# Two-layer trunk of gated feed-forwards, pooling and three-branch attention, final norm

A Trainium2 kernel in Tile, and a series of changes to it. Each change is traced through the code, then its result is given.

The kernel keeps 512 tokens as eight transposed [128, 512] tiles and runs two layers, each a gated feed-forward, a mixer with pooling and three attention branches, and a second feed-forward. Weights and activations are split by ScalarE and VectorE into a high and a low float32r part, and `mm3` sums three products per term in one PSUM bank. `run_steps` walks a list of fetch and run pairs and issues each weight fetch after the first three one unit ahead of its use. Tiles come from tagged pools with fixed slot counts; a tile takes its slot at its first write and gives it up after its last access. The scheduler derives the semaphores from these accesses, and `issue_after` adds order edges on one engine.

## The inputs

The reference program's inputs, by name, type and shape:

~~~text
x: float32 [1, 512, 1024]
ffn1_norm: float32 [2, 1024]
ffn1_w_gate: float32 [2, 1024, 2816]
ffn1_w_up: float32 [2, 1024, 2816]
ffn1_w_down: float32 [2, 2816, 1024]
mix_norm: float32 [2, 1024]
w_in: float32 [2, 1024, 4400]
cmp_pos: float32 [2, 32, 64]
cmp_k_w1: float32 [2, 2048, 256]
cmp_k_w2: float32 [2, 256, 64]
cmp_v_w1: float32 [2, 2048, 256]
cmp_v_w2: float32 [2, 256, 64]
pool_w: float32 [2, 4, 128, 128]
pool_scale: float32 [2, 512]
w_branch_pool: float32 [2, 512, 1024]
w_branch_nsa: float32 [2, 1024, 1024]
w_out: float32 [2, 1024, 1024]
ffn2_norm: float32 [2, 1024]
ffn2_w_gate: float32 [2, 1024, 2816]
ffn2_w_up: float32 [2, 1024, 2816]
ffn2_w_down: float32 [2, 2816, 1024]
final_norm: float32 [1024]
~~~

## The kernel

This version passes the check below.

~~~python
from contextlib import ExitStack
import numpy as np
import concourse.bacc as _bacc
import concourse.bass as bass
import concourse.tile as tile
from concourse import mybir
from concourse.bass_utils import run_bass_kernel_spmd
from concourse.masks import make_identity
F32 = mybir.dt.float32
F32R = mybir.dt.float32r
AF = mybir.ActivationFunctionType
ALU = mybir.AluOpType
AX = mybir.AxisListType
P = 128
T = 512
TB = T // P
D = 1024
ND = D // P
DEPTH = 2
NFF = 2816 // P
H = 16
G = 2
DH = 64
NCMP = 31
EPS = 1e-6
MASKED = 1e30
OFF_KC, OFF_KS, OFF_KW, OFF_GATE = 1024, 1280, 1536, 1792
OFF_POOL, OFF_GP, OFF_GA = 1840, 2352, 3376
SLOPES = [float(np.float32(2.0 ** (-(h + 1) / 2))) for h in range(H)]
BANKS = {"mm": 2, "sc": 2, "pt": 3, "pv": 1}
FF_CHUNKS = ((0, 8), (8, 8), (16, 6))
ROWS = {"ffn1_norm": 0, "mix_norm": 16, "ffn2_norm": 32, "final_norm": 48,
        "pool_scale": 56, "cmp_pos": 64}
N_ROWS = 96
def f32(ap):
    return ap.bitcast(F32)
def bc(ap, axis, n):
    return ap.unsqueeze(axis).broadcast_to(
        list(ap.shape[:axis]) + [n] + list(ap.shape[axis:])
    )
class Trunk:
    def __init__(self, ctx, tc, io):
        self.tc, self.nc, self.io = tc, tc.nc, io
        self.dx, self.first = {}, None
        self.sb = ctx.enter_context(tc.tile_pool(name="sb", bufs=1))
        self.ps = ctx.enter_context(
            tc.tile_pool(name="ps", bufs=2, space=bass.MemoryType.PSUM)
        )
        self.dr = ctx.enter_context(
            tc.tile_pool(name="dr", bufs=1, space=bass.MemoryType.DRAM)
        )
    def unit(self, tag, bufs, dt=F32, name=None, shape=(P, T)):
        return self.sb.tile(list(shape), dt, tag=tag, bufs=bufs, name=name or tag)
    def whole(self, shape, name, bufs=1):
        n = int(np.prod(shape[1:]))
        t = self.unit(name, bufs, F32, name, (P, -(-n // 64) * 64))[:, :n]
        return t if len(shape) == 2 else t.rearrange("p (a b) -> p a b", a=shape[1])
    def s(self, name="s"):
        return self.unit("s", 5, F32, name)
    def pr(self, name="pr"):
        return self.unit("pr", 5, F32R, name)
    def big(self, dt, name):
        return self.unit("A", 3, dt, name, (P, 8, T))
    def sm(self, w, name="sm"):
        return self.unit("sm", 12, F32, name, (P, w))
    def bank(self, tag):
        return self.ps.tile([P, T], F32, tag=tag, bufs=BANKS[tag], name="ps_" + tag)
    def load(self, src, kt, cols):
        if self.first is not None:
            v, self.first = self.first, None
            return v
        raw = self.unit("wr", 3, F32, "wr", (P, 2048))
        v = raw[:, : kt * cols].rearrange("p (k c) -> p k c", k=kt)
        self.nc.sync.dma_start(v, src.rearrange("(k p) c -> p k c", p=P))
        return v
    def wsplit(self, v):
        a, b = v.shape[1], v.shape[2]
        out = []
        for nm in ("wh", "wl"):
            t = self.unit("w", 6, F32R, nm, (P, 1024))
            out.append(t[:, : a * b].rearrange("p (a b) -> p a b", a=a))
        hi, lo = out
        self.split(hi, lo, v)
        return hi, lo
    def split(self, hi, lo, src):
        self.nc.scalar.activation(hi, src, AF.Copy)
        self.nc.vector.tensor_sub(lo, src, f32(hi))
    def mm3(self, out, terms, first=True, last=True):
        n = len(terms)
        for i, (lh, ll, rh, rl) in enumerate(terms):
            self.nc.tensor.matmul(out, lh, rh, start=first and i == 0, stop=False)
            self.nc.tensor.matmul(out, lh, rl, start=False, stop=False)
            self.nc.tensor.matmul(out, ll, rh, start=False,
                                  stop=last and i == n - 1)
    def proj(self, tag, w, act):
        out = self.bank(tag)
        hi, lo = w
        self.mm3(
            out,
            [(hi[:, k], lo[:, k], act[k][0], act[k][1]) for k in range(hi.shape[1])],
        )
        return out
    def constants(self):
        nc, io = self.nc, self.io
        const = self.whole
        self.ident = const((P, P), "ident")
        make_identity(nc, self.ident)
        self.ones = const((P, P), "ones")
        nc.vector.memset(self.ones, 1.0)
        small = const((P, 64), "small")
        self.mhalf, self.qcol, self.block = (small[:, a:b] for a, b in ((0, 4), (4, 12), (12, 14)))
        nc.vector.memset(self.mhalf, -0.5)
        self.cols = const((P, N_ROWS), "cols")
    def load_columns(self, names):
        nc, io = self.nc, self.io
        rows = self.s("rows")[:, :P]
        r0 = min(ROWS[nm] for nm in names)
        n = 0
        for nm in names:
            src = io[nm]
            if nm == "cmp_pos":
                src = src.rearrange("l (a b) c -> (l a) (b c)", b=2)
            elif nm == "final_norm":
                src = src.rearrange("(k c) -> k c", c=P)
            else:
                src = src.rearrange("l (k c) -> (l k) c", c=P)
            r = ROWS[nm] - r0
            n = max(n, r + src.shape[0])
            nc.scalar.dma_start(rows[r : r + src.shape[0]], src)
        pt = self.bank("pv")
        nc.tensor.transpose(pt[:, :n], rows[:n], self.ident[:n, :n])
        nc.vector.tensor_copy(self.cols[:, r0 : r0 + n], pt[:, :n])
    def constants2(self):
        nc = self.nc
        const = self.whole
        self.dist = const((P, T), "dist")
        nc.gpsimd.iota(self.dist, pattern=[[-1, T]], base=384, channel_multiplier=1,
                       allow_small_or_imprecise_dtypes=True)
        nc.gpsimd.affine_select(out=self.dist, in_=self.dist, pattern=[[-1, T]],
                                compare_op=ALU.is_ge, fill=MASKED, base=384,
                                channel_multiplier=1)
        self.distc = const((P, T), "distc")
        for j in range(4):
            sl = self.distc[32 * j : 32 * j + 32]
            nc.gpsimd.iota(sl, pattern=[[1, T]], base=-31, channel_multiplier=-16,
                           allow_small_or_imprecise_dtypes=True)
            nc.gpsimd.affine_select(out=sl, in_=sl, pattern=[[1, T]],
                                    compare_op=ALU.is_ge, fill=MASKED, base=-31,
                                    channel_multiplier=-16)
        for h in range(H):
            e = h % 2
            nc.gpsimd.memset(self.qcol[e * DH : e * DH + DH, h // 2 : h // 2 + 1],
                             -(DH ** -0.5) / SLOPES[h])
        nc.gpsimd.memset(self.block, 0.0)
        for j in range(4):
            nc.gpsimd.memset(self.block[32 * j : 32 * j + 32, j % 2 : j % 2 + 1], 1.0)
        self.ramp = const((P, 4, 16), "ramp")
        for g in range(4):
            for t in range(2 << g):
                nc.gpsimd.memset(self.ramp[:, g, t : t + 1],
                                 float(np.float32((2 << g) / (t + 1))))
    def gain(self, x, col):
        g = self.cols[:, col : col + 1]
        hi = self.unit("xg", 16, F32R, "xh")
        lo = self.unit("xg", 16, F32R, "xl")
        self.gained = (
            self.nc.scalar.activation(hi, x, AF.Copy, scale=g),
            self.nc.vector.scalar_tensor_tensor(lo, x, g, f32(hi), ALU.mult, ALU.subtract),
        )
        return hi, lo
    def norm_piece(self, d, x, row, split=True):
        nc = self.nc
        if d == 0:
            self.xnext = []
        if split:
            self.xnext.append(self.gain(x, row + d))
        if d == 0:
            self.acc = self.s("acc")
            nc.scalar.activation(self.acc, x, AF.Square)
        else:
            sq = self.s("sq")
            nc.scalar.activation(sq, x, AF.Square)
            nc.vector.tensor_add(self.acc, self.acc, sq)
        if d == ND - 1:
            self.xg, self.inv = self.xnext, None
    def stats(self):
        nc = self.nc
        st = self.bank("pv")
        for tb in range(TB):
            nc.tensor.matmul(st[:, 2 * tb : 2 * tb + 2], self.acc[:, tb * P : tb * P + P],
                             self.ones[:, :2], start=True, stop=True)
        self.inv_rms(st[:, : 2 * TB : 2])
        R = self.inv_rms_rows() if self.xg else None
        self.inv = (self.inv[0], R)
    @property
    def R(self):
        if self.inv is None:
            self.stats()
        return self.inv[1]
    @property
    def rcol(self):
        if self.inv is None:
            self.stats()
        return self.inv[0]
    def inv_rms(self, sums):
        v = self.sm(TB, "v")
        self.nc.vector.tensor_scalar(v, sums, 1.0 / D, EPS, ALU.mult, ALU.add)
        rcol = self.whole((P, TB), "rcol", 2)
        self.nc.gpsimd.tensor_tensor(rcol, v, self.mhalf, op=ALU.pow)
        self.inv = (rcol, None)
    def inv_rms_rows(self):
        nc = self.nc
        dg = self.s("dg").rearrange("p (b c) -> p b c", b=TB)
        nc.vector.tensor_mul(dg, bc(self.ident, 1, TB), bc(self.rcol, 2, P))
        rp = self.bank("pv")
        nc.tensor.matmul(rp, self.ones, dg.rearrange("p b c -> p (b c)"), start=True, stop=True)
        R = self.unit("R", 1, F32, "R")
        nc.vector.tensor_copy(R, rp)
        return R
    def run_steps(self, steps, nxt=0):
        fetches = [i for i, (f, _) in enumerate(steps) if f]
        for i, (_, run) in enumerate(steps):
            while nxt < len(fetches) and (nxt == 0 or fetches[nxt - 1] <= i):
                steps[fetches[nxt]][0]()
                nxt += 1
            run()
    def units(self, src, n, kt, cols, cut, use, rows=False, pre=None):
        steps = []
        per = (kt if rows else cols) // cut
        for b in range(n):
            box = {}
            for u in range(per):
                def fetch(b=b, u=u, box=box):
                    if u == 0:
                        box["raw"] = self.load(src(b), kt, cols)
                    raw, sl = box["raw"], slice(u * cut, u * cut + cut)
                    box[u] = self.wsplit(raw[:, sl] if rows else raw[:, :, sl])
                    if pre:
                        pre(b * per + u)
                def run(b=b, u=u, box=box):
                    use(b * per + u, box.pop(u))
                steps.append((fetch, run))
        return steps
    def ffn(self, wg, wu, wd, on_x):
        nc = self.nc
        steps = []
        for ci, (f0, nf) in enumerate(FF_CHUNKS):
            last = ci == len(FF_CHUNKS) - 1
            st = {"act": []}
            def cols(w, f0=f0):
                return lambda b: w[:, f0 * P + b * 256 : f0 * P + b * 256 + 256]
            def gate(i, w, st=st):
                g = self.proj("sc", w, self.xg)
                z = st[i] = self.s("z")
                nc.vector.tensor_mul(z, g, self.R)
                nc.scalar.activation(z, z, AF.Silu)
            def up(i, w, st=st):
                up = self.proj("pt", w, self.xg)
                if i % 4 == 0:
                    st["t"] = self.big(F32R, "act")
                z, u = st.pop(i), self.s("u")
                nc.vector.tensor_mul(u, up, self.R)
                nc.vector.tensor_mul(u, u, z)
                hi, lo = st["t"][:, i % 4], st["t"][:, 4 + i % 4]
                self.split(hi, lo, u)
                st["act"].append((hi, lo))
            def down(d, w, st=st, last=last):
                o = self.proj("mm", w, st["act"])
                x = self.x[d]
                nc.vector.scalar_tensor_tensor(x, o, 0.5, x, ALU.mult, ALU.add)
                if last:
                    on_x(d, x)
            g = self.units(cols(wg), nf // 2, 8, 256, P, gate)
            u = self.units(cols(wu), nf // 2, 8, 256, P, up)
            for i in range(0, nf, 2):
                steps += g[i : i + 2] + u[i : i + 2]
            steps += self.units(
                lambda b, f0=f0, nf=nf: wd[f0 * P : (f0 + nf) * P, b * 256 : b * 256 + 256],
                4, nf, 256, P, down)
        return steps
    def key_cmp_in(self, j, w):
        p = self.proj("mm", w, self.xg)
        xt = self.unit("pc", 2, F32, "Xc").rearrange("p (g t) -> p g t", g=G)
        for g in range(G):
            for par in range(2):
                rows = slice(g * DH, g * DH + DH)
                self.nc.vector.tensor_mul(xt[par * DH : par * DH + DH, g],
                                          p[rows, par::2], self.R[rows, par::2])
        self.Xc[j] = xt
    def keys(self, br, w):
        nc = self.nc
        p = self.proj("mm", w, self.xg)
        kk = self.s("kk")
        nc.vector.tensor_mul(kk, p, self.R)
        for g in range(G):
            same = slice(g * DH, g * DH + DH)
            other = slice(DH - g * DH, 2 * DH - g * DH)
            src, hi, lo = kk[same], self.KH[g], self.KL[g]
            nc.scalar.activation(hi[same, br], src, AF.Copy)
            nc.vector.tensor_sub(lo[same, br], src, f32(hi[same, br]))
            nc.scalar.activation(hi[other, br], src, AF.Copy)
            nc.vector.tensor_sub(lo[other, br], src, f32(hi[same, br]))
    def values(self, tb):
        nc = self.nc
        p = self.bank("mm")
        blk = slice(tb * P, tb * P + P)
        self.mm3(p[:, :304], [(xh[:, blk], xl[:, blk], self.wvh[:, k, :304],
                               self.wvl[:, k, :304]) for k, (xh, xl) in enumerate(self.xg)])
        pv = p[:, :256].rearrange("p (a c) -> p a c", a=4)
        r = self.rcol[:, tb : tb + 1]
        nc.scalar.activation(self.V[:, tb, :, 0], pv, AF.Copy, scale=r)
        nc.vector.scalar_tensor_tensor(self.V[:, tb, :, 1], pv, r,
                                       f32(self.V[:, tb, :, 0]), ALU.mult, ALU.subtract)
        nc.scalar.activation(self.gates[:, tb], p[:, 256:304], AF.Sigmoid, scale=r)
    def key_value_steps(self, l):
        nc = self.nc
        w_in = self.io["w_in"][l]
        self.Xc = [None, None]
        box = {}
        def fetch_kv(br):
            off = (OFF_KS, OFF_KW)[br]
            if br == 0:
                self.wvh, self.wvl = self.big(F32R, "wvh"), self.big(F32R, "wvl")
            raw = self.load(w_in[:, off : off + 256], 8, 256)
            box[br] = self.wsplit(raw[:, :, :P])
            c = slice(br * P, br * P + P)
            self.split(self.wvh[:, :, c], self.wvl[:, :, c], raw[:, :, P:])
            if br == 1:
                gr = self.s("gr")[:, : 8 * 48].rearrange("p (k c) -> p k c", k=8)
                nc.sync.dma_start(
                    gr, w_in[:, OFF_GATE : OFF_GATE + 48].rearrange("(k p) c -> p k c", p=P))
                self.split(self.wvh[:, :, 256:304], self.wvl[:, :, 256:304], gr)
        def run_kv(br):
            if br == 0:
                self.KH = [self.unit("K", 4, F32R, "KH", (P, 2, T)) for _ in range(G)]
                self.KL = [self.unit("K", 4, F32R, "KL", (P, 2, T)) for _ in range(G)]
            self.keys(br, box.pop(br))
        def run_v(tb):
            if tb == 0:
                self.V = self.unit("V", 1, F32R, "V", (P, TB, 4, 2, DH))
                self.gates = self.unit("gates", 1, F32, "gates", (P, TB, 48))
            self.values(tb)
        steps = self.units(lambda b: w_in[:, OFF_KC : OFF_KC + 256], 1, 8, 256, P, self.key_cmp_in)
        steps += [(lambda br=br: fetch_kv(br), lambda br=br: run_kv(br)) for br in range(2)]
        steps += [(None, lambda tb=tb: run_v(tb)) for tb in range(TB)]
        return steps
    def compress_steps(self, l, which):
        nc, io = self.nc, self.io
        w1 = io[("cmp_k_w1", "cmp_v_w1")[which]][l]
        w2 = io[("cmp_k_w2", "cmp_v_w2")[which]][l]
        pos = self.cols[:, ROWS["cmp_pos"] + 16 * l : ROWS["cmp_pos"] + 16 * l + 16]
        st = {}
        def blocks(i):
            X = self.Xc[which]
            bl = self.s("bl")[:, :256].rearrange("p (k m) -> p k m", k=4)
            nc.vector.memset(bl[:, :, 62:], 0.0)
            b4 = bl[:, :, :62].rearrange("p k (g n) -> p k g n", g=G)
            for g in range(G):
                src = bass.AP(tensor=X.tensor, offset=X[:, g, 4 * i : 4 * i + 1].offset,
                              ap=[list(X.ap[0]), [1, 4], [8, NCMP]])
                nc.vector.tensor_add(b4[:, :, g], src, bc(pos[:, 4 * i : 4 * i + 4], 2, NCMP))
            hl = self.pr("blk").rearrange("p (k r m) -> p k r m", k=4, r=2)
            self.split(hl[:, :, 0], hl[:, :, 1], bl)
            st[i] = hl.rearrange("p k r m -> p k (r m)")
        def use(i, w):
            if i == 0:
                st["hid"] = self.bank("sc")
            bl = st.pop(i)
            for k in range(4):
                for part in range(2):
                    nc.tensor.matmul(st["hid"][:, :256], bl[:, k], w[part][:, k],
                                     start=i + k + part == 0, stop=i == 3 and k == 3 and part == 1)
        steps = self.units(lambda b: w1[b * 1024 : b * 1024 + 1024], 2, 8, 256, 4, use, rows=True,
                           pre=blocks)
        steps.append((None, lambda: self.compress_out(w2, st["hid"], which)))
        return steps
    def compress_out(self, w2, hid, which):
        nc = self.nc
        hs = self.s("hs")[:62, :256]
        nc.scalar.activation(hs, hid[64:126, :256], AF.Copy)
        nc.vector.tensor_add(hs, hid[:62, :256], hs)
        nc.scalar.activation(hs, hs, AF.Gelu_apprx_tanh)
        tp = self.bank("pt")
        for c in range(2):
            nc.tensor.transpose(tp[:, c * 62 : c * 62 + 62], hs[:, c * P : c * P + P],
                                self.ident[:62, :62])
        w2r = self.s("w2r")[:, :128].rearrange("p (c d) -> p c d", c=2)
        nc.sync.dma_start(w2r, w2.rearrange("(c p) d -> p c d", p=P))
        w2h, w2l = self.pr("w2h"), self.pr("w2l")
        if which == 0:
            hh, hl = self.pr("hh")[:, :124], self.pr("hl")[:, :124]
            self.split(hh, hl, tp[:, :124])
            w2h, w2l = (w[:, :256].rearrange("p (c r d) -> p c r d", c=2, r=2)
                        for w in (w2h, w2l))
            self.split(w2h, w2l, bc(w2r, 2, 2))
            kp = self.bank("pv")
            self.mm3(kp[:, :62], [
                (w2h[:, c].rearrange("p r d -> p (r d)"), w2l[:, c].rearrange("p r d -> p (r d)"),
                 hh[:, c * 62 : c * 62 + 62], hl[:, c * 62 : c * 62 + 62]) for c in range(2)])
            self.Kc = []
            for g in range(G):
                kc = self.unit("Kc", 2, F32R, "Kc", (P, 2, 224))
                nc.gpsimd.memset(f32(kc), 0.0)
                self.split(kc[:, 0, 96:127], kc[:, 1, 96:127], kp[:, g * NCMP : g * NCMP + NCMP])
                self.Kc.append(kc)
            return
        hh, hl = (self.pr(n).rearrange("p (a j n) -> p a j n", a=4, j=4) for n in ("hh", "hl"))
        nc.gpsimd.memset(f32(hh), 0.0)
        nc.gpsimd.memset(f32(hl), 0.0)
        src = bc(tp[:, :124].rearrange("p (a n) -> p a n", a=4), 2, 4)
        for a in range(4):
            self.split(hh[:, a, :, :NCMP], hl[:, a, :, :NCMP], src[:, a])
        w2h, w2l = (w[:, :128].rearrange("p (c d) -> p c d", c=2) for w in (w2h, w2l))
        self.split(w2h, w2l, w2r)
        self.Vc = []
        for g in range(G):
            vp = self.bank("pv")
            self.mm3(vp[:, :DH], [
                (hh[:, 2 * c + g].rearrange("p j n -> p (j n)"),
                 hl[:, 2 * c + g].rearrange("p j n -> p (j n)"), w2h[:, c], w2l[:, c])
                for c in range(2)])
            vm = self.s("vm")[:, :128].rearrange("p (j d) -> p j d", j=2)
            nc.vector.tensor_mul(vm, bc(vp[:, :DH], 1, 2), bc(self.block, 2, DH))
            vc = self.unit("Vc", 2, F32R, "Vc", (P, 2, 2, DH))
            self.split(vc[:, :, 0], vc[:, :, 1], vm)
            self.Vc.append(vc)
    def pool_weights(self, l):
        nc = self.nc
        pw = self.s("pw").rearrange("p (g c) -> p g c", g=4)
        nc.sync.dma_start(pw, self.io["pool_w"][l].rearrange("g c d -> c g d"))
        self.pwh, self.pwl = (self.wvh[:, i : i + 4, 384:] for i in (0, 4))
        self.split(self.pwh, self.pwl, pw)
        self.mixed = self.big(F32R, "mixed")
    def pool_unit(self, l, g, w):
        nc = self.nc
        if g == 0:
            self.pool_weights(l)
        p = self.proj("mm", w, self.xg)
        u = self.s("u")
        nc.vector.tensor_mul(u, p, self.R)
        a = u
        for st in range(g + 1):
            sh = 1 << st
            b = self.s("win")
            nc.vector.tensor_copy(b[:, :sh], a[:, :sh])
            nc.vector.tensor_add(b[:, sh:], a[:, sh:], a[:, : T - sh])
            a = b
        n = 2 << g
        nc.vector.tensor_mul(a[:, :n], a[:, :n], self.ramp[:, g, :n])
        nc.vector.scalar_tensor_tensor(a, a, 1.0 / n, u, ALU.mult, ALU.subtract)
        dh, dl = self.pr("dh"), self.pr("dl")
        self.split(dh, dl, a)
        self.delta[g] = (dh, dl)
    def pool_mix(self, l, g):
        nc = self.nc
        dh, dl = self.delta.pop(g)
        p = self.bank("mm")
        self.mm3(p, [(self.pwh[:, g], self.pwl[:, g], dh, dl)])
        sc = self.cols[:, ROWS["pool_scale"] + 4 * l + g : ROWS["pool_scale"] + 4 * l + g + 1]
        hi, lo = self.mixed[:, g], self.mixed[:, 4 + g]
        nc.scalar.activation(hi, p, AF.Copy, scale=sc)
        nc.vector.scalar_tensor_tensor(lo, p, sc, f32(hi), ALU.mult, ALU.subtract)
    def query_unit(self, m, w):
        nc = self.nc
        p = self.proj("mm", w, self.xg)
        qn = self.s("qn")
        nc.vector.scalar_tensor_tensor(qn, p, self.qcol[:, m : m + 1], self.R, ALU.mult, ALU.mult)
        for e in range(2):
            q = self.unit("x", 8, F32R, "q")
            me, other = slice(e * DH, e * DH + DH), slice(DH - e * DH, 2 * DH - e * DH)
            nc.scalar.activation(q[me], qn[me], AF.Copy)
            nc.vector.tensor_sub(q[other], qn[me], f32(q[me]))
            self.qs[2 * m + e] = q
    def cmp_probs(self, qd):
        nc = self.nc
        kc = self.Kc[qd // 2]
        sp = self.bank("sc")
        for j in range(4):
            for part in range(2):
                nc.tensor.matmul(sp, kc[:, part, 96 - 32 * j : 224 - 32 * j], self.qs[4 * qd + j],
                                 start=j + part == 0, stop=j == 3 and part == 1)
        st = self.s("st")
        nc.vector.tensor_add(st, sp, self.distc)
        tp = self.bank("pt")
        for qb in range(TB):
            nc.tensor.transpose(tp[:, qb * P : qb * P + P], st[:, qb * P : qb * P + P], self.ident)
        t3 = tp.rearrange("p (a n) -> p a n", n=32)
        m = self.sm(16, "mc")
        nc.vector.tensor_reduce(m, t3, axis=AX.X, op=ALU.min)
        nc.vector.tensor_scalar(m, m, 1e20, None, ALU.min)
        e = self.s("ec")
        e3 = e.rearrange("p (a n) -> p a n", n=32)
        nc.vector.tensor_sub(e3, t3, bc(m, 2, 32))
        for j in range(4):
            ej = e3[:, j::4]
            nc.scalar.activation(ej, ej, AF.Exp, scale=-SLOPES[4 * qd + j])
        c = self.sm(16, "cc")
        nc.vector.tensor_reduce(c, e3, axis=AX.X, op=ALU.add)
        nc.vector.tensor_scalar(c, c, 1e-30, None, ALU.max)
        nc.vector.reciprocal(c, c)
        c3 = c.rearrange("p (b j) -> p b j", j=4)
        nc.vector.tensor_mul(c3, c3, self.gates[:, :, 12 * qd : 12 * qd + 12 : 3])
        nc.gpsimd.tensor_mul(e3, e3, bc(c, 2, 32))
        tp = self.bank("pt")
        for qb in range(TB):
            nc.tensor.transpose(tp[:, qb * P : qb * P + P], e[:, qb * P : qb * P + P], self.ident)
        self.pc[qd] = []
        for e in range(2):
            pc = self.unit("pc", 2, F32R, "pc")
            me, other = slice(e * DH, e * DH + DH), slice(DH - e * DH, 2 * DH - e * DH)
            nc.scalar.activation(pc[me], tp[me], AF.Copy)
            nc.vector.tensor_sub(pc[other], tp[me], f32(pc[me]))
            self.pc[qd].append(pc)
    def head_probs(self, h):
        nc = self.nc
        g, q = h // 8, self.qs.pop(h)
        m, c = self.sm(8, "m"), self.sm(8, "c")
        probs = self.probs[h] = {}
        def slot():
            i = self.tpos % 16
            self.tpos += 1
            return self.tbuf[i // 8][:, i % 8]
        def softmax_num(t, sp, i, nk):
            nc.vector.tensor_tensor_reduce(t, sp, self.dist[:, T - nk :], SLOPES[h], 3e38,
                                           ALU.add, ALU.min, m[:, i : i + 1])
            nc.scalar.activation(t, t, AF.Exp, scale=-1.0, bias=m[:, i : i + 1],
                                 accum_out=c[:, i : i + 1])
        for qb in range(TB):
            nk = P * (qb + 1)
            qq = q[:, qb * P : qb * P + P]
            if qb < 2:
                sp = self.bank("sc")[:, : 2 * nk]
                for i, K in enumerate((self.KH[g], self.KL[g])):
                    nc.tensor.matmul(sp, qq, K[:, :, :nk], start=i == 0, stop=i == 1)
                t2 = slot()[:, : 2 * nk].rearrange("p (r k) -> p r k", r=2)
                s2 = sp.rearrange("p (r k) -> p r k", r=2)
                for br in range(2):
                    softmax_num(t2[:, br], s2[:, br], 2 * qb + br, nk)
                    probs[qb, br] = t2[:, br]
            else:
                for br in range(2):
                    sp = self.bank("sc")[:, :nk]
                    for i, K in enumerate((self.KH[g], self.KL[g])):
                        nc.tensor.matmul(sp, qq, K[:, br, :nk], start=i == 0, stop=i == 1)
                    t = slot()[:, :nk]
                    softmax_num(t, sp, 2 * qb + br, nk)
                    probs[qb, br] = t
            ci = c[:, 2 * qb : 2 * qb + 2]
            nc.vector.reciprocal(ci, ci)
            nc.vector.tensor_mul(ci, ci, self.gates[:, qb, 3 * h + 1 : 3 * h + 3])
            for br in range(2):
                t = probs[qb, br]
                nc.vector.tensor_scalar(t, t, ci[:, br : br + 1], None, ALU.mult)
    def head_out(self, h):
        nc = self.nc
        g, probs = h // 8, self.probs.pop(h)
        ops = []
        for br in range(2):
            for kbs in ((0,), (1,), (2, 3)):
                tp = self.bank("pt")
                w, place = 0, []
                for kb in kbs:
                    place.append((kb, w))
                    for qb in range(kb, TB):
                        nc.tensor.transpose(tp[:, w : w + P],
                                            probs[qb, br][:, kb * P : kb * P + P], self.ident)
                        w += P
                ph, pl = self.pr("ph"), self.pr("pl")
                self.split(ph[:, :w], pl[:, :w], tp[:, :w])
                for kb, w0 in place:
                    n = T - kb * P
                    for pp in (ph, pl):
                        ops.append((self.V[:, kb, 2 * br + g].rearrange("p a d -> p (a d)"),
                                    pp[:, w0 : w0 + n], n))
        ops.append((self.Vc[g][:, h % 2].rearrange("p a d -> p (a d)"),
                    self.pc[h // 4][h % 4 // 2], T))
        out = self.bank("pv")
        for i, (lhsT, rhs, n) in enumerate(ops):
            nc.tensor.matmul(out[:, T - n :], lhsT, rhs, start=i == 0, stop=i == len(ops) - 1)
        tmp = self.s("otmp")
        nc.scalar.activation(tmp[:DH], out[DH:], AF.Copy)
        r = (h % 2) * DH
        nc.vector.tensor_add(self.o[r : r + DH, h // 2], out[:DH], tmp[:DH])
    def mixer(self, l, on_x):
        nc, io = self.nc, self.io
        w_in = io["w_in"][l]
        def scratch(name):
            return self.dr.tile([ND, P, T], F32, tag=f"{name}{l}", name=f"{name}{l}")
        dx, dP, dB, dA = (scratch(n) for n in ("dx", "dP", "dB", "dA"))
        self.dx[l] = dx
        self.qs, self.pc, self.probs, self.delta = {}, {}, {}, {}
        def win(off):
            return lambda b: w_in[:, off + b * 256 : off + b * 256 + 256]
        def gate_to(dst):
            def use(d, w):
                p = self.proj("mm", w, self.xg)
                z = self.s("z")
                nc.vector.tensor_mul(z, p, self.R)
                nc.sync.dma_start(dst[d], z)
            return use
        def branch_pool(i, w):
            mixed = [(self.mixed[:, g], self.mixed[:, 4 + g]) for g in range(4)]
            for j in range(2):
                c = slice(j * P, j * P + P)
                p = self.proj("mm", (w[0][:, :, c], w[1][:, :, c]), mixed)
                z = self.s("bp")
                nc.scalar.activation(z, p, AF.Copy)
                nc.sync.dma_start(dB[2 * i + j], z)
        def pairs(off, use):
            return self.units(win(off), 4, 8, 256, P, use)
        q = pairs(0, self.query_unit)
        gp, ga = pairs(OFF_GP, gate_to(dP)), pairs(OFF_GA, gate_to(dA))
        u = self.units(win(OFF_POOL), 2, 8, 256, P, lambda g, w: self.pool_unit(l, g, w))
        bp = self.units(lambda b: io["w_branch_pool"][l][:, b * T : b * T + T], 2, 4, T, 256,
                        branch_pool)
        steps = self.key_value_steps(l)
        ck, cv = self.compress_steps(l, 0), self.compress_steps(l, 1)
        mix = [(None, lambda g=g: self.pool_mix(l, g)) for g in range(4)]
        steps += [ck[0], u[0], ck[1], u[1], ck[2], mix[0], u[2], ck[3], mix[1], u[3], cv[0],
                  mix[2], q[0], cv[1], ck[4], mix[3], q[1], cv[2], bp[0], cv[3], bp[1], cv[4],
                  bp[2]]
        def start():
            self.tbuf, self.tpos = [self.big(F32, "tbuf") for _ in range(2)], 0
            self.o = self.big(F32, "o")
        steps += [bp[3], (None, start)]
        fill = [gp[0:1] + q[2:3], gp[1:2] + q[3:4], gp[2:3], gp[3:4],
                gp[4:5] + q[4:5], gp[5:6] + q[5:6], gp[6:7], gp[7:8],
                ga[0:1] + q[6:7], ga[1:2] + q[7:8], ga[2:3], ga[3:4],
                ga[4:5], ga[5:6], ga[6:7], ga[7:8]]
        for h in range(H):
            if h % 4 == 0:
                steps.append((None, lambda h=h: self.cmp_probs(h // 4)))
            steps.append((None, lambda h=h: self.head_probs(h)))
            if h:
                steps.append((None, lambda h=h: self.head_out(h - 1)))
            steps += fill[h]
        steps.append((None, lambda: self.head_out(H - 1)))
        oh, merged, streams, nx = [], [], {}, [None] * ND
        box = {}
        def split_out():
            for k in range(ND):
                hi, lo = self.unit("xg", 16, F32R, "oh"), self.unit("xg", 16, F32R, "ol")
                self.split(hi, lo, self.o[:, k])
                oh.append((hi, lo))
            box["mh"], box["ml"] = self.big(F32R, "mh"), self.big(F32R, "ml")
        steps.append((None, split_out))
        def pre_nsa(d):
            tiles = [self.s(n) for n in ("sA", "sP", "bP")]
            for t, src in zip(tiles, (dA, dP, dB)):
                nc.sync.dma_start(t, src[d])
            for t in tiles[:2]:
                nc.scalar.activation(t, t, AF.Sigmoid)
            nc.gpsimd.tensor_mul(tiles[2], tiles[2], tiles[1])
            streams[d] = tiles
        def branch_nsa(d, w):
            p = self.proj("mm", w, oh)
            sA, _, mP = streams.pop(d)
            nc.vector.tensor_mul(sA, p, sA)
            nc.vector.tensor_add(sA, sA, mP)
            hi, lo = box["mh"][:, d], box["ml"][:, d]
            self.split(hi, lo, sA)
            merged.append((hi, lo))
        def pre_out(d):
            nx[d] = self.unit("x", 8, F32, "x")
            nc.sync.dma_start(nx[d], dx[d])
        def out(d, w):
            p = self.proj("mm", w, merged)
            nc.vector.tensor_add(nx[d], p, nx[d])
            on_x(d, nx[d])
            if d == ND - 1:
                self.x = nx
        def cols(name):
            return lambda b: io[name][l][:, b * 256 : b * 256 + 256]
        steps += self.units(cols("w_branch_nsa"), 4, 8, 256, P, branch_nsa, pre=pre_nsa)
        steps += self.units(cols("w_out"), 4, 8, 256, P, out, pre=pre_out)
        return steps
    def run(self):
        nc, io = self.nc, self.io
        xin = self.big(F32, "xin").rearrange("p k t -> p (k t)").rearrange(
            "p (b c) -> p b c", b=TB)
        self.constants()
        self.load_columns(["ffn1_norm"])
        steps = self.steps()
        for i in range(4):
            nc.sync.dma_start(
                xin[:, :, i * 256 : i * 256 + 256],
                io["x"][0, :, i * 256 : i * 256 + 256].rearrange("(b p) c -> p b c", p=P),
            )
        self.first = self.unit("wr", 3, F32, "wr", (P, 2048)).rearrange("p (k c) -> p k c", k=8)
        for c in (slice(0, P), slice(P, 2 * P)):
            nc.sync.dma_start(self.first[:, :, c],
                              io["ffn1_w_gate"][0][:, c].rearrange("(k p) c -> p k c", p=P))
        self.x, self.xg = [self.unit("x", 8, F32, "x") for _ in range(ND)], []
        tps = []
        for d in range(ND):
            tp = self.bank(("mm", "sc", "pt", "mm", "sc", "pt", "pt", "pv")[d])
            for tb in range(TB):
                nc.tensor.transpose(tp[:, tb * P : tb * P + P],
                                    xin[:, tb, d * P : d * P + P], self.ident)
            self.xg.append(self.gain(tp, ROWS["ffn1_norm"] + d))
            tps.append(tp)
            if d == 5:
                with self.tc.issue_after(self.gained[0].ins), \
                        self.tc.issue_after(self.gained[1].ins):
                    steps[0][0]()
                    nc.vector.tensor_copy(self.x[1], tps[1])
        ms = self.sm(TB, "ms")
        sq = self.big(F32, "sq").rearrange("p k t -> p (k t)")[:, :D]
        with self.tc.issue_after(self.gained[0].ins), self.tc.issue_after(self.gained[1].ins):
            for d in (4, 0, 2, 7, 3, 5, 6):
                if d in (4, 7):
                    nc.scalar.activation(self.x[d], tps[d], AF.Copy)
                else:
                    nc.vector.tensor_copy(self.x[d], tps[d])
            steps[1][0]()
            for tb in range(TB):
                nc.scalar.activation(sq, xin[:, tb], AF.Square, accum_out=ms[:, tb : tb + 1])
            steps[2][0]()
        self.inv_rms(ms)
        self.inv = (self.inv[0], self.inv_rms_rows())
        self.load_columns(["mix_norm", "ffn2_norm", "final_norm", "pool_scale", "cmp_pos"])
        self.constants2()
        self.run_steps(steps, 3)
        self.stats()
        for d in range(ND):
            g = ROWS["final_norm"] + d
            nc.vector.tensor_scalar(self.x[d], self.x[d], self.cols[:, g : g + 1], None, ALU.mult)
        ot = [self.big(F32, "ot").rearrange("p k t -> p (k t)") for _ in range(2)]
        for tb in range(TB):
            row = ot[tb // 2][:, (tb % 2) * D : (tb % 2) * D + D]
            r = self.rcol[:, tb : tb + 1]
            for i in range(2):
                tp = self.bank(("mm", "sc", "pt", "mm", "sc", "pt", "pt", "mm")[2 * tb + i])
                for j in range(4):
                    nc.tensor.transpose(tp[:, j * P : j * P + P],
                                        self.x[4 * i + j][:, tb * P : tb * P + P], self.ident)
                dst = row[:, i * T : i * T + T]
                if i == 0:
                    nc.scalar.activation(dst, tp, AF.Copy, scale=r)
                else:
                    nc.vector.tensor_scalar(dst, tp, r, None, ALU.mult)
                nc.sync.dma_start(io["out"][0, tb * P : tb * P + P, i * T : i * T + T], dst)
    def steps(self):
        io = self.io
        steps = []
        for l in range(DEPTH):
            final = l == DEPTH - 1
            def to_mix(d, x, l=l):
                self.norm_piece(d, x, ROWS["mix_norm"] + 8 * l)
                self.nc.sync.dma_start(self.dx[l][d], x)
            def to_ffn2(d, x, l=l):
                self.norm_piece(d, x, ROWS["ffn2_norm"] + 8 * l)
            def to_next(d, x, l=l, final=final):
                self.norm_piece(d, x, ROWS["ffn1_norm"] + 8 * (l + 1), split=not final)
            f1, f2 = ([io[f"{n}_w_{m}"][l] for m in ("gate", "up", "down")]
                      for n in ("ffn1", "ffn2"))
            steps += self.ffn(*f1, to_mix) + self.mixer(l, to_ffn2) + self.ffn(*f2, to_next)
        return steps
def trunk(tc, io):
    with ExitStack() as ctx:
        Trunk(ctx, tc, io).run()
def kernel(**inputs):
    arrays = {n: np.ascontiguousarray(a) for n, a in inputs.items()}
    nc = _bacc.Bacc("TRN2", target_bir_lowering=False, num_devices=1)
    io = {
        n: nc.dram_tensor(f"in_{n}_dram", a.shape, mybir.dt.from_np(a.dtype),
                          kind="ExternalInput").ap()
        for n, a in arrays.items()
    }
    io["out"] = nc.dram_tensor("out_0_dram", arrays["x"].shape,
                               mybir.dt.from_np(arrays["x"].dtype), kind="ExternalOutput").ap()
    with tile.TileContext(nc) as tc:
        trunk(tc, io)
    r = run_bass_kernel_spmd(nc, [{f"in_{n}_dram": a for n, a in arrays.items()}], core_ids=[0])
    return r.results[0]["out_0_dram"]
~~~

## The check

Each version is built for the chip and then run in the instruction-level simulator with its race detector on. The run must end, and the outputs must be finite and agree with the reference within bounds. A version can fail by a data race (a PSUM bank conflict among them), a semaphore race, a deadlock, NaN or inf, wrong values, a read of memory that it has not written, or a refusal by the build. The simulator fills memory that was never written with NaN and refuses most reads of bytes that still belong to an earlier tile. Tile gives a tile its slot at its first write; tiles of one tag take their slots in the order in which the code first writes them, while other ready work may be reordered; a deadlock over slots is found when the kernel is built.

## Change 1, to the kernel above

~~~diff
--- before.py
+++ after.py
@@ -41,7 +41,7 @@
 class Trunk:
     def __init__(self, ctx, tc, io):
         self.tc, self.nc, self.io = tc, tc.nc, io
-        self.dx, self.first = {}, None
+        self.dx, self.first, self.done, self.hi_first = {}, None, None, 0
         self.sb = ctx.enter_context(tc.tile_pool(name="sb", bufs=1))
         self.ps = ctx.enter_context(
             tc.tile_pool(name="ps", bufs=2, space=bass.MemoryType.PSUM)
@@ -81,6 +81,7 @@
             out.append(t[:, : a * b].rearrange("p (a b) -> p a b", a=a))
         hi, lo = out
         self.split(hi, lo, v)
+        self.fresh = hi, lo
         return hi, lo
     def split(self, hi, lo, src):
         self.nc.scalar.activation(hi, src, AF.Copy)
@@ -90,11 +91,23 @@
         for i, (lh, ll, rh, rl) in enumerate(terms):
             self.nc.tensor.matmul(out, lh, rh, start=first and i == 0, stop=False)
             self.nc.tensor.matmul(out, lh, rl, start=False, stop=False)
-            self.nc.tensor.matmul(out, ll, rh, start=False,
-                                  stop=last and i == n - 1)
+            end = self.nc.tensor.matmul(out, ll, rh, start=False,
+                                        stop=last and i == n - 1)
+        return end
     def proj(self, tag, w, act):
+        if self.done is not None:
+            out, self.done = self.done, None
+            return out
         out = self.bank(tag)
         hi, lo = w
+        if self.hi_first:
+            self.hi_first -= 1
+            n = len(act)
+            ops = [(hi[:, k], a) for k in range(n) for a in act[k]]
+            ops += [(lo[:, k], act[k][0]) for k in range(n)]
+            for i, (a, b) in enumerate(ops):
+                self.nc.tensor.matmul(out, a, b, start=i == 0, stop=i == 3 * n - 1)
+            return out
         self.mm3(
             out,
             [(hi[:, k], lo[:, k], act[k][0], act[k][1]) for k in range(hi.shape[1])],
@@ -111,7 +124,15 @@
         self.mhalf, self.qcol, self.block = (small[:, a:b] for a, b in ((0, 4), (4, 12), (12, 14)))
         nc.vector.memset(self.mhalf, -0.5)
         self.cols = const((P, N_ROWS), "cols")
-    def load_columns(self, names):
+    def keep_busy(self, out, n, after=None):
+        for i in range(n):
+            with ExitStack() as ctx:
+                if after is not None:
+                    ctx.enter_context(self.tc.issue_after(after.ins))
+                nxt = self.nc.tensor.transpose(out[:, :P], self.ones, self.ident)
+            after = nxt
+        return after
+    def load_columns(self, names, busy=None):
         nc, io = self.nc, self.io
         rows = self.s("rows")[:, :P]
         r0 = min(ROWS[nm] for nm in names)
@@ -127,6 +148,8 @@
             r = ROWS[nm] - r0
             n = max(n, r + src.shape[0])
             nc.scalar.dma_start(rows[r : r + src.shape[0]], src)
+        if busy is not None:
+            self.keep_busy(busy, 7)
         pt = self.bank("pv")
         nc.tensor.transpose(pt[:, :n], rows[:n], self.ident[:n, :n])
         nc.vector.tensor_copy(self.cols[:, r0 : r0 + n], pt[:, :n])
@@ -679,40 +702,59 @@
         xin = self.big(F32, "xin").rearrange("p k t -> p (k t)").rearrange(
             "p (b c) -> p b c", b=TB)
         self.constants()
-        self.load_columns(["ffn1_norm"])
+        out = self.bank("sc")
+        self.load_columns(["ffn1_norm"], out)
+        self.keep_busy(out, 5)
         steps = self.steps()
+        self.first = self.unit("wr", 3, F32, "wr", (P, 2048)).rearrange("p (k c) -> p k c", k=8)
+        def first_weights(c):
+            nc.sync.dma_start(self.first[:, :, c],
+                              io["ffn1_w_gate"][0][:, c].rearrange("(k p) c -> p k c", p=P))
         for i in range(4):
             nc.sync.dma_start(
                 xin[:, :, i * 256 : i * 256 + 256],
                 io["x"][0, :, i * 256 : i * 256 + 256].rearrange("(b p) c -> p b c", p=P),
             )
-        self.first = self.unit("wr", 3, F32, "wr", (P, 2048)).rearrange("p (k c) -> p k c", k=8)
-        for c in (slice(0, P), slice(P, 2 * P)):
-            nc.sync.dma_start(self.first[:, :, c],
-                              io["ffn1_w_gate"][0][:, c].rearrange("(k p) c -> p k c", p=P))
+            if i == 0:
+                first_weights(slice(0, P))
+        first_weights(slice(P, 2 * P))
         self.x, self.xg = [self.unit("x", 8, F32, "x") for _ in range(ND)], []
-        tps = []
-        for d in range(ND):
-            tp = self.bank(("mm", "sc", "pt", "mm", "sc", "pt", "pt", "pv")[d])
+        w0, tps = [], []
+        def turn(d):
+            tp = self.bank(("mm", "sc", "pt", "mm", "pt", "pt", "pv", "mm")[d])
             for tb in range(TB):
-                nc.tensor.transpose(tp[:, tb * P : tb * P + P],
-                                    xin[:, tb, d * P : d * P + P], self.ident)
+                last = nc.tensor.transpose(tp[:, tb * P : tb * P + P],
+                                           xin[:, tb, d * P : d * P + P], self.ident)
             self.xg.append(self.gain(tp, ROWS["ffn1_norm"] + d))
             tps.append(tp)
-            if d == 5:
-                with self.tc.issue_after(self.gained[0].ins), \
-                        self.tc.issue_after(self.gained[1].ins):
-                    steps[0][0]()
-                    nc.vector.tensor_copy(self.x[1], tps[1])
+            return last
+        def first_unit(d):
+            (hi, lo), (xh, xl) = w0[0], self.xg[d]
+            return self.mm3(out, [(hi[:, d], lo[:, d], xh, xl)], d == 0, d == ND - 1)
+        turn(0)
+        last = turn(1)
+        with self.tc.issue_after(self.gained[0].ins), self.tc.issue_after(self.gained[1].ins):
+            steps[0][0]()
+            w0.append(self.fresh)
+            nc.scalar.activation(self.x[0], tps[0], AF.Copy)
+        last = self.keep_busy(out, 16, last)
+        for ts, us in (((), (0,)), ((2, 3), (1,)), ((4, 5), (2, 3)), ((6, 7), (4, 5, 6, 7))):
+            for use, ds in ((turn, ts), (first_unit, us)):
+                for d in ds:
+                    with self.tc.issue_after(last.ins):
+                        nxt = use(d)
+                    last = nxt
+        self.done, self.hi_first = out, 1
         ms = self.sm(TB, "ms")
         sq = self.big(F32, "sq").rearrange("p k t -> p (k t)")[:, :D]
         with self.tc.issue_after(self.gained[0].ins), self.tc.issue_after(self.gained[1].ins):
-            for d in (4, 0, 2, 7, 3, 5, 6):
-                if d in (4, 7):
+            nc.vector.tensor_copy(self.x[1], tps[1])
+            steps[1][0]()
+            for d in (2, 3, 4, 5, 6, 7):
+                if d in (2, 6):
                     nc.scalar.activation(self.x[d], tps[d], AF.Copy)
                 else:
                     nc.vector.tensor_copy(self.x[d], tps[d])
-            steps[1][0]()
             for tb in range(TB):
                 nc.scalar.activation(sq, xin[:, tb], AF.Square, accum_out=ms[:, tb : tb + 1])
             steps[2][0]()
~~~

The change interleaves the first gate unit's matmuls with the input transposes, adds filler transposes through `keep_busy`, and has `proj` return the finished bank once and then run one high-part-first product. Two things are to be checked: whether the `mm` bank that `turn(7)` writes is released by reads that need nothing after it, and whether `out` starts its sum afresh after the filler transposes.

`BANKS` gives `mm` two slots, and `turn` takes that tag for units 0, 3 and 7. Bank `tps[0]` has three readers: the two instructions of `gain` in `turn(0)`, and `nc.scalar.activation(self.x[0], tps[0], AF.Copy)`. That copy is written after `turn(1)`, in an `issue_after` block whose `gained` pair belongs to `turn(1)`, and `self.x[0]` takes the first of eight `x` slots. The three reads need only units 0 and 1, so this bank frees for `turn(7)` while `tps[3]` still waits for its later copy.

The fillers, 7 + 5 + 16 transposes, write `out[:, :P]`. `first_unit(0)` passes `d == 0` as `first`, so its first matmul has `start=True` and covers 128 partitions and 512 columns. The Trainium skill's page "PSUM — Partial Sum Buffer" says that such a matmul clears the written-bits of the whole bank and overwrites. The other 23 products carry `start=False` and add; the interleaved `turn` transposes write other banks. `proj` then hands `out` to `gate` once, and the next call sums its own 24 products.

Verdict: it passes the check.

Result: the version passed the check.

## Change 2, to the kernel above

~~~diff
--- before.py
+++ after.py
@@ -109,6 +109,7 @@
         nc.vector.memset(self.ones, 1.0)
         small = const((P, 64), "small")
         self.mhalf, self.qcol, self.block = (small[:, a:b] for a, b in ((0, 4), (4, 12), (12, 14)))
+        self.ramp = [small[:, a : a + (2 << g)] for g, a in enumerate((16, 18, 22, 30))]
         nc.vector.memset(self.mhalf, -0.5)
         self.cols = const((P, N_ROWS), "cols")
     def load_columns(self, names):
@@ -154,10 +155,9 @@
         nc.gpsimd.memset(self.block, 0.0)
         for j in range(4):
             nc.gpsimd.memset(self.block[32 * j : 32 * j + 32, j % 2 : j % 2 + 1], 1.0)
-        self.ramp = const((P, 4, 16), "ramp")
         for g in range(4):
             for t in range(2 << g):
-                nc.gpsimd.memset(self.ramp[:, g, t : t + 1],
+                nc.gpsimd.memset(self.ramp[g][:, t : t + 1],
                                  float(np.float32((2 << g) / (t + 1))))
     def gain(self, x, col):
         g = self.cols[:, col : col + 1]
@@ -361,6 +361,9 @@
                 nc.vector.tensor_add(b4[:, :, g], src, bc(pos[:, 4 * i : 4 * i + 4], 2, NCMP))
             hl = self.pr("blk").rearrange("p (k r m) -> p k r m", k=4, r=2)
             self.split(hl[:, :, 0], hl[:, :, 1], bl)
+            if i == 1:
+                st["w2r"] = self.whole((P, 2, DH), "w2r")
+                nc.sync.dma_start(st["w2r"], w2.rearrange("(c p) d -> p c d", p=P))
             st[i] = hl.rearrange("p k r m -> p k (r m)")
         def use(i, w):
             if i == 0:
@@ -372,9 +375,9 @@
                                      start=i + k + part == 0, stop=i == 3 and k == 3 and part == 1)
         steps = self.units(lambda b: w1[b * 1024 : b * 1024 + 1024], 2, 8, 256, 4, use, rows=True,
                            pre=blocks)
-        steps.append((None, lambda: self.compress_out(w2, st["hid"], which)))
+        steps.append((None, lambda: self.compress_out(st["w2r"], st["hid"], which)))
         return steps
-    def compress_out(self, w2, hid, which):
+    def compress_out(self, w2r, hid, which):
         nc = self.nc
         hs = self.s("hs")[:62, :256]
         nc.scalar.activation(hs, hid[64:126, :256], AF.Copy)
@@ -384,8 +387,6 @@
         for c in range(2):
             nc.tensor.transpose(tp[:, c * 62 : c * 62 + 62], hs[:, c * P : c * P + P],
                                 self.ident[:62, :62])
-        w2r = self.s("w2r")[:, :128].rearrange("p (c d) -> p c d", c=2)
-        nc.sync.dma_start(w2r, w2.rearrange("(c p) d -> p c d", p=P))
         w2h, w2l = self.pr("w2h"), self.pr("w2l")
         if which == 0:
             hh, hl = self.pr("hh")[:, :124], self.pr("hl")[:, :124]
@@ -446,7 +447,7 @@
             nc.vector.tensor_add(b[:, sh:], a[:, sh:], a[:, : T - sh])
             a = b
         n = 2 << g
-        nc.vector.tensor_mul(a[:, :n], a[:, :n], self.ramp[:, g, :n])
+        nc.vector.tensor_mul(a[:, :n], a[:, :n], self.ramp[g])
         nc.vector.scalar_tensor_tensor(a, a, 1.0 / n, u, ALU.mult, ALU.subtract)
         dh, dl = self.pr("dh"), self.pr("dl")
         self.split(dh, dl, a)
@@ -617,7 +618,7 @@
         ck, cv = self.compress_steps(l, 0), self.compress_steps(l, 1)
         mix = [(None, lambda g=g: self.pool_mix(l, g)) for g in range(4)]
         steps += [ck[0], u[0], ck[1], u[1], ck[2], mix[0], u[2], ck[3], mix[1], u[3], cv[0],
-                  mix[2], q[0], cv[1], ck[4], mix[3], q[1], cv[2], bp[0], cv[3], bp[1], cv[4],
+                  mix[2], q[0], cv[1], ck[4], q[1], mix[3], cv[2], bp[0], cv[3], bp[1], cv[4],
                   bp[2]]
         def start():
             self.tbuf, self.tpos = [self.big(F32, "tbuf") for _ in range(2)], 0
@@ -645,13 +646,17 @@
             box["mh"], box["ml"] = self.big(F32R, "mh"), self.big(F32R, "ml")
         steps.append((None, split_out))
         def pre_nsa(d):
-            tiles = [self.s(n) for n in ("sA", "sP", "bP")]
+            tiles = [self.s("sA")] + [self.unit("pr", 5, F32, n) for n in ("sP", "bP")]
             for t, src in zip(tiles, (dA, dP, dB)):
                 nc.sync.dma_start(t, src[d])
             for t in tiles[:2]:
                 nc.scalar.activation(t, t, AF.Sigmoid)
             nc.gpsimd.tensor_mul(tiles[2], tiles[2], tiles[1])
             streams[d] = tiles
+        def pre_nsa2(d):
+            for i in ((0, 1) if d == 0 else (d + 1,)):
+                if i < ND:
+                    pre_nsa(i)
         def branch_nsa(d, w):
             p = self.proj("mm", w, oh)
             sA, _, mP = streams.pop(d)
@@ -671,7 +676,7 @@
                 self.x = nx
         def cols(name):
             return lambda b: io[name][l][:, b * 256 : b * 256 + 256]
-        steps += self.units(cols("w_branch_nsa"), 4, 8, 256, P, branch_nsa, pre=pre_nsa)
+        steps += self.units(cols("w_branch_nsa"), 4, 8, 256, P, branch_nsa, pre=pre_nsa2)
         steps += self.units(cols("w_out"), 4, 8, 256, P, out, pre=pre_out)
         return steps
     def run(self):
~~~

The change moves `ramp` into `small`, loads `w2r` early into its own tile, runs `q[1]` before `mix[3]`, and fetches the `pre_nsa` streams one unit further ahead. Two things are to be checked: whether the single `w2r` slot passes from one `compress_out` to the next `blocks(1)` without a cycle, and whether the five `pr` slots suffice for the tiles held across `mix[3]` and `pre_nsa2`.

`w2r` has one slot, and each `compress_steps` call has its own `st`. `run_steps` fetches one unit ahead, so the `blocks(1)` load for `cv[1]` is written in step `q[0]`, before `ck[4]` reads the earlier tile in `self.split(w2h, w2l, bc(w2r, 2, 2))`. The load waits for those two reads. They need `hid` and slots of other tags; the second load's first reader is `cv[4]`. The slot passes on without a circle.

Entering `ck[4]`, group 3's `dh` and `dl` hold two `pr` slots; `hh`, `hl` and `w2h` make five, and `w2l` waits. `mix[3]` releases `dh` and `dl`. It needs an `mm` bank, behind that of `q[1]`, which ends when `qn` is written to an `s` tile. Neither needs `w2l`, so this ready work goes first.

`pre_nsa2(0)` writes four `pr` tiles, but each `sP` ends at the GpSimd product. Two `bP` remain, leaving three slots for the `ph`, `pl` pairs of `head_out(15)`. `pre_nsa2(1)` then reaches four: `bP` 0 to 2 and one `sP`.

Verdict: it passes the check.

Result: the version passed the check.

## Change 3, to the kernel above

~~~diff
--- before.py
+++ after.py
@@ -707,11 +707,13 @@
         ms = self.sm(TB, "ms")
         sq = self.big(F32, "sq").rearrange("p k t -> p (k t)")[:, :D]
         with self.tc.issue_after(self.gained[0].ins), self.tc.issue_after(self.gained[1].ins):
-            for d in (4, 0, 2, 7, 3, 5, 6):
-                if d in (4, 7):
-                    nc.scalar.activation(self.x[d], tps[d], AF.Copy)
+            for d, tp in enumerate(tps):
+                xt = self.unit("x", 8, F32, "x")
+                if d in (1, 4, 7):
+                    nc.scalar.activation(xt, tp, AF.Copy)
                 else:
-                    nc.vector.tensor_copy(self.x[d], tps[d])
+                    nc.vector.tensor_copy(xt, tp)
+                self.x.append(xt)
             steps[1][0]()
             for tb in range(TB):
                 nc.scalar.activation(sq, xin[:, tb], AF.Square, accum_out=ms[:, tb : tb + 1])
~~~

The change replaces the copies of `tps` into `self.x` with a loop over all eight banks that allocates a new `x` tile for each and appends it to `self.x`. Two things are to be checked: whether each `self.x[d]` that `down` reads is a tile that a copy has filled, and whether the eight `x` slots cover every `x` tile live at once.

`self.x` still begins as `[self.unit("x", 8, F32, "x") for _ in range(ND)]`, eight tiles without a slot. At `d == 5` the copy of `tps[1]` writes `self.x[1]`. The new loop fills eight further tiles and calls `self.x.append(xt)`, so these stand at indices 8 to 15. `down` runs for `d` from 0 to 7 and takes `x = self.x[d]`; for `d` of 0 that is a tile of the first eight which no copy has filled.

The tag has eight slots. `self.x[1]` keeps one past `down(0)`, since `down(1)` reads it; the eight appended tiles pass through the other seven, since each ends with the copy that fills it. Every slot has then been occupied.

The first write of `self.x[0]` is `nc.vector.scalar_tensor_tensor(x, o, 0.5, x, ALU.mult, ALU.add)` in `down(0)`, which also takes `x` as its input. The tile receives its slot at this very instruction, and the input is read before any result lands. Those bytes still belong to an appended tile, so the simulator refuses the read; the residual sum has no input of its own.

Verdict: it reads memory that it has not written, or goes out of bounds.

Result: the version read memory that it had not written, or went out of bounds.

~~~text
RuntimeError: Attempt to read data for sbuf tensor x_94 (id: 13) accessed memory that's potentially conflicting with
  - x_181 (line 53, 
~~~

## Change 4, to the kernel above

~~~diff
--- before.py
+++ after.py
@@ -41,7 +41,7 @@
 class Trunk:
     def __init__(self, ctx, tc, io):
         self.tc, self.nc, self.io = tc, tc.nc, io
-        self.dx, self.first = {}, None
+        self.dx = {}
         self.sb = ctx.enter_context(tc.tile_pool(name="sb", bufs=1))
         self.ps = ctx.enter_context(
             tc.tile_pool(name="ps", bufs=2, space=bass.MemoryType.PSUM)
@@ -66,9 +66,6 @@
     def bank(self, tag):
         return self.ps.tile([P, T], F32, tag=tag, bufs=BANKS[tag], name="ps_" + tag)
     def load(self, src, kt, cols):
-        if self.first is not None:
-            v, self.first = self.first, None
-            return v
         raw = self.unit("wr", 3, F32, "wr", (P, 2048))
         v = raw[:, : kt * cols].rearrange("p (k c) -> p k c", k=kt)
         self.nc.sync.dma_start(v, src.rearrange("(k p) c -> p k c", p=P))
@@ -686,11 +683,9 @@
                 xin[:, :, i * 256 : i * 256 + 256],
                 io["x"][0, :, i * 256 : i * 256 + 256].rearrange("(b p) c -> p b c", p=P),
             )
-        self.first = self.unit("wr", 3, F32, "wr", (P, 2048)).rearrange("p (k c) -> p k c", k=8)
-        for c in (slice(0, P), slice(P, 2 * P)):
-            nc.sync.dma_start(self.first[:, :, c],
-                              io["ffn1_w_gate"][0][:, c].rearrange("(k p) c -> p k c", p=P))
-        self.x, self.xg = [self.unit("x", 8, F32, "x") for _ in range(ND)], []
+            if i == 1:
+                steps[0][0]()
+        self.x, self.xg = [], []
         tps = []
         for d in range(ND):
             tp = self.bank(("mm", "sc", "pt", "mm", "sc", "pt", "pt", "pv")[d])
@@ -699,19 +694,16 @@
                                     xin[:, tb, d * P : d * P + P], self.ident)
             self.xg.append(self.gain(tp, ROWS["ffn1_norm"] + d))
             tps.append(tp)
-            if d == 5:
-                with self.tc.issue_after(self.gained[0].ins), \
-                        self.tc.issue_after(self.gained[1].ins):
-                    steps[0][0]()
-                    nc.vector.tensor_copy(self.x[1], tps[1])
         ms = self.sm(TB, "ms")
         sq = self.big(F32, "sq").rearrange("p k t -> p (k t)")[:, :D]
         with self.tc.issue_after(self.gained[0].ins), self.tc.issue_after(self.gained[1].ins):
-            for d in (4, 0, 2, 7, 3, 5, 6):
-                if d in (4, 7):
-                    nc.scalar.activation(self.x[d], tps[d], AF.Copy)
+            for d, tp in enumerate(tps):
+                xt = self.unit("x", 8, F32, "x")
+                if d in (1, 4, 7):
+                    nc.scalar.activation(xt, tp, AF.Copy)
                 else:
-                    nc.vector.tensor_copy(self.x[d], tps[d])
+                    nc.vector.tensor_copy(xt, tp)
+                self.x.append(xt)
             steps[1][0]()
             for tb in range(TB):
                 nc.scalar.activation(sq, xin[:, tb], AF.Square, accum_out=ms[:, tb : tb + 1])
~~~

The change drops `self.first`, calls the first fetch inside the input load loop, and builds `self.x` by allocating and appending one tile per copied bank. Two things are to be checked: whether `steps[0][0]()` there loads the right weights and leaves `box["raw"]` valid for `steps[1][0]()`, and whether `self.x` holds exactly the eight filled tiles in order when `down` reads it.

`steps = self.steps()` stands before the input loop, and `steps[0]` is unit `u == 0` of `gate` in layer 0. Its fetch calls `self.load(src(b), kt, cols)` with `f0` and `b` both 0, so a new `wr` tile receives columns 0 to 255 of `ffn1_w_gate` for all eight row blocks. `box["raw"]` keeps it, and `wsplit` takes columns 0 to 127. `steps[1]` shares that `box` and splits columns 128 to 255. The tile is released only after this second split, and the next load, in `steps[2][0]()`, has two more `wr` slots. The three early fetches fill six `w` slots, which is the tag's count.

`self.x` starts as `[]`. The eight `tps` banks use `mm` twice, `sc` twice, `pt` three times and `pv` once, exactly the counts in `BANKS`, so all stay live for the copy loop. `enumerate(tps)` appends `xt` in the order 0 to 7, each after its copy is written. `down` indexes 0 to 7, so every residual read finds its copied tile, and eight tiles fit the eight `x` slots.

Verdict: it passes the check.

Result: the version passed the check.

## Change 5, on top of change 2

~~~diff
--- before.py
+++ after.py
@@ -375,9 +375,9 @@
                                      start=i + k + part == 0, stop=i == 3 and k == 3 and part == 1)
         steps = self.units(lambda b: w1[b * 1024 : b * 1024 + 1024], 2, 8, 256, 4, use, rows=True,
                            pre=blocks)
-        steps.append((None, lambda: self.compress_out(st["w2r"], st["hid"], which)))
+        steps.append((None, lambda: self.compress_out(w2, st["hid"], which)))
         return steps
-    def compress_out(self, w2r, hid, which):
+    def compress_out(self, w2, hid, which):
         nc = self.nc
         hs = self.s("hs")[:62, :256]
         nc.scalar.activation(hs, hid[64:126, :256], AF.Copy)
@@ -387,6 +387,8 @@
         for c in range(2):
             nc.tensor.transpose(tp[:, c * 62 : c * 62 + 62], hs[:, c * P : c * P + P],
                                 self.ident[:62, :62])
+        w2r = self.s("w2r")[:, :128].rearrange("p (c d) -> p c d", c=2)
+        nc.sync.dma_start(w2r, w2.rearrange("(c p) d -> p c d", p=P))
         w2h, w2l = self.pr("w2h"), self.pr("w2l")
         if which == 0:
             hh, hl = self.pr("hh")[:, :124], self.pr("hl")[:, :124]
~~~

The change has `compress_out` take `w2` again and load it into an `s` tile, while `blocks(1)` keeps its own load into the `w2r` tile. Two things are to be checked: whether the `s` and `pr` slots that `compress_out` needs are freed by work not waiting on it, and whether the `w2r` slot, written in `blocks` without a reader, is released for its next write.

In `ck[4]`, `hs` and the new `w2r` take two of five `s` slots; `hs` ends at its two transposes. Group 3's `dh` and `dl` still hold two `pr` slots, so `hh`, `hl` and `w2h` bring that tag to five, and `w2l` waits. `w2r` in `s` is held until the split that writes `w2l`.

`mix[3]` frees `dh` and `dl`. Its matmuls read those two tiles and `pwh`, `pwl`, and write an `mm` bank taken after the one of `q[1]`. That earlier bank ends when `qn` is written. In `s`, `w2r`, the `bl` that `cv[2]` fetched and `qn` make three of five. Neither `qn` nor `mix[3]` waits for `w2l`, so `mix[3]` runs, `w2l` gets its slot, and the split releases `w2r`.

The tag `w2r` has one slot and four tiles, one from `blocks(1)` of each of two compressions in two layers. Each tile's one access is its own DMA, because `compress_out` now reads the `s` tile. The slot is released when that DMA completes, and the next load follows.

Verdict: it passes the check.

Result: the version passed the check.

## Change 6, on top of change 1

~~~diff
--- before.py
+++ after.py
@@ -748,13 +748,14 @@
         ms = self.sm(TB, "ms")
         sq = self.big(F32, "sq").rearrange("p k t -> p (k t)")[:, :D]
         with self.tc.issue_after(self.gained[0].ins), self.tc.issue_after(self.gained[1].ins):
-            nc.vector.tensor_copy(self.x[1], tps[1])
+            for d, tp in enumerate(tps):
+                xt = self.unit("x", 8, F32, "x")
+                if d in (1, 4, 7):
+                    nc.scalar.activation(xt, tp, AF.Copy)
+                else:
+                    nc.vector.tensor_copy(xt, tp)
+                self.x.append(xt)
             steps[1][0]()
-            for d in (2, 3, 4, 5, 6, 7):
-                if d in (2, 6):
-                    nc.scalar.activation(self.x[d], tps[d], AF.Copy)
-                else:
-                    nc.vector.tensor_copy(self.x[d], tps[d])
             for tb in range(TB):
                 nc.scalar.activation(sq, xin[:, tb], AF.Square, accum_out=ms[:, tb : tb + 1])
             steps[2][0]()
~~~

The change copies all eight `tps` banks in one loop after the transposes, into newly allocated `x` tiles appended to `self.x`, ahead of `steps[1][0]()`. Two things are to be checked: whether the last read of `tps[0]` can run before `turn(7)` takes its `mm` bank, and whether each `self.x[d]` that `down` reads is a tile that a copy has filled.

The tag `mm` has two slots, taken by `turn(0)` and `turn(3)`; `turn(7)` asks for a third bank. `tps[0]` is read by `gain`, by the early copy into `self.x[0]`, and now again by the loop. The loop stands inside `issue_after` on `self.gained`, set last by `gain` in `turn(7)`. For `d` of 0 and 3 the loop uses `nc.vector.tensor_copy(xt, tp)`, so both copies are ordered behind `gained[1]`, the `scalar_tensor_tensor` of `turn(7)`.

The circle closes so. The first transpose of `turn(7)` waits for one of two `mm` slots. Both banks stay held until the loop's copies have read them. Those copies wait for `gained[1]`, which reads the bank that `turn(7)` has yet to write. With zero slots free, none of the three can be scheduled.

The list is a second fault: `self.x` already holds eight tiles, so the appended ones stand at 8 to 15, and `down(1)` would read the unfilled `self.x[1]`. That read would come only in a run, whereas the slot circle is found while the kernel is built.

Verdict: it deadlocks.

Result: the version deadlocked.

~~~text
DeadlockException: Deadlock detected!
Tile Kc_12375 (needed by I-12376, InstMemset from kernel.py::426) is waiting for a slot of tag 'Kc' (without tag= or offset=, a tile's tag is its name) of pool 'sb' (bufs=2); all of that tag's slots are held by Kc_3266, Kc_3270.
Tile wr_491 (needed by I-492, InstDMACopy from kernel.py::74) is waiting for a slot of tag 'wr' (without tag= or offset=, a tile's tag is its name) of pool 'sb' (bufs=3); all of that tag's slots are held by wr_100, wr_258, wr_423.
Tile ps_mm_211 (needed by I-212, InstMatmult from kernel.py::726) is waiting for a slot of tag 'mm' of pool 'ps' (bufs=2); all of that tag's slots are held by ps_mm_115, ps_mm_166.
If the tiles on a line above must be live at the same time, raise bufs= for their tag or give some of them another tag.
  line 815, in kernel: with tile.TileContext(nc) as tc:
~~~
